# A change to a kernel

A Trainium2 kernel in Tile. Each change is traced through the code before it is run; then its result is given, and at the end why.

## The inputs

From the reference program:

~~~python
D_MODEL = 1024
BATCH = 1
SEQ = 512
DEPTH = 2
CHUNK = 64
QBLK = 128
POOL_WIDTH = D_MODEL
POOL_GROUPS = 4
POOL_GROUP = POOL_WIDTH // POOL_GROUPS
POOL_WINDOWS = (2, 4, 8, 16)
DIFF_QK_DIM = 128
DIFF_V_DIM = 2 * DIFF_QK_DIM
DIFF_HEADS = D_MODEL // DIFF_V_DIM
DIFF_QK_WIDTH = DIFF_HEADS * 2 * DIFF_QK_DIM
DIFF_V_WIDTH = DIFF_HEADS * DIFF_V_DIM
ROT_DIM = DIFF_QK_DIM // 4
ROPE_THETA = 500000.0
N_BRANCHES = 2
IN_WIDTH = POOL_WIDTH + 2 * DIFF_QK_WIDTH + DIFF_V_WIDTH + N_BRANCHES * D_MODEL
FFN_HIDDEN = -(-8 * D_MODEL // (3 * 256)) * 256
NORM_EPS = 1e-6
HEAD_DIM = 64
BRANCH_WIDTH = D_MODEL
N_BRANCH = 3
SSM_INNER = BRANCH_WIDTH
SSM_HEAD_DIM = 64
SSM_HEADS = SSM_INNER // SSM_HEAD_DIM
SSM_GROUPS = 4
SSM_HEADS_PER_GROUP = SSM_HEADS // SSM_GROUPS
SSM_STATE = 128
SSM_CONV_DIM = SSM_INNER + 2 * SSM_GROUPS * SSM_STATE
CONV_WIDTH = 4
SSD_CHUNK = 128
SWA_HEADS = BRANCH_WIDTH // HEAD_DIM
SWA_KV_HEADS = 4
SWA_GROUP = SWA_HEADS // SWA_KV_HEADS
def setup_inputs(seed=0):
    out = dict(first_inputs(seed))
    for name, value in second_inputs(seed + 1).items():
        if name != "x":
            out[name + "_2"] = value
    return out
def setup_inputs(seed=0):
    import zlib
    import numpy as np
    out = dict(_drawn_inputs(seed))
    spreads = {}
    factors = {'q_norm_g': 5.807,
     'k_norm_g': 5.933,
     'lam_k2': 4.165,
     'subln_g': 4.354,
     'pool_scale': 4.314,
     'norm2_g': 2.721,
     'conv_b_2': 41.787,
     'sinks_2': 64.0,
     'gate_bias_2': 15.19,
     'norm_w_2': 3.75,
     'd_skip_2': 64.0,
     'ssm_norm_w_2': 5.798,
     'f_bias_2': 64.0}
    for name, (base, spread) in spreads.items():
        noise = np.random.default_rng([zlib.crc32(name.encode()), seed]).standard_normal(out[name].shape)
        drawn = base * np.exp(spread * noise) if base else spread * noise
        out[name] = __import__('jax').numpy.asarray(drawn.astype(out[name].dtype))
    for name, factor in factors.items():
        out[name] = (out[name] * factor).astype(out[name].dtype)
    return out
~~~

## The kernel

This version passes the check below. Parts that the changes do not touch are left out, as marked.

~~~python
import math
from contextlib import ExitStack
import numpy as np
import concourse.bass as bass
import concourse.tile as tile
from concourse import mybir
F32 = mybir.dt.float32
F32R = mybir.dt.float32r
BF16 = mybir.dt.bfloat16
AF = mybir.ActivationFunctionType
ALU = mybir.AluOpType
AX = mybir.AxisListType.X
P = 128
S = 512
D = 1024
KT = D // P
TT = S // P
WK = 2
NG = 6
NA = 4
NT = 2
NSA = 3
EPS = 1e-6
NEG = -1e30
HID = 2816
FFN_GROUPS = ((0, 8), (8, 8), (16, 6))
def const_arrays():
    f = np.float32
    ar = np.arange(P)
    tok = (np.arange(TT)[None, :] * P + ar[:, None]).astype(f)
    def tables(theta, rot):
        inv = (f(theta) ** (-np.arange(0, rot, 2, dtype=f) / f(rot))).astype(f)
        ang = (tok[:, :, None] * inv[None, None, :]).astype(f)
        return np.cos(ang).astype(f), np.sin(ang).astype(f)
    c1, s1 = tables(500000.0, 32)
    c2, s2 = (np.tile(t.transpose(2, 1, 0).reshape(32, S), (4, 1)) for t in tables(10000.0, 64))
    chunk = np.where((ar[:, None] < 64) & (ar[None, :] >= 64), NEG, 0.0)
    causal = np.where(ar[None, :] > ar[:, None], NEG, 0.0)
    prev = np.where(ar[None, :] > ar[:, None], 0.0, NEG)
    oneh = np.zeros((P, 16))
    for h in range(16):
        oneh[h, h] = -8.0
        oneh[32 + h, h] = -8.0
    parts = [
        ("ident", np.eye(P)),
        ("triones", np.concatenate([(ar[:, None] <= ar[None, :]) * 1.0, np.ones((P, S - P))], 1)),
        ("strict", (ar[:, None] > ar[None, :]) * 1.0),
        ("chunk", np.concatenate([np.zeros((P, S - P)), chunk], 1)),
        ("band", np.concatenate([prev, causal], 1)),
        ("inv", np.broadcast_to(1.0 / (np.arange(16) + 1.0), (P, 16))),
        ("oneh", oneh),
        ("c1", c1.reshape(P, -1)),
        ("s1", s1.reshape(P, -1)),
        ("c2", c2),
        ("s2", s2),
    ]
    return {n: np.ascontiguousarray(a, dtype=f) for n, a in parts}
def offsets(parts):
    off, o = {}, 0
    for n, w in parts:
        off[n] = (o, w)
        o += w
    return off, o
CONST_COLS = [("ident", P), ("triones", S), ("oneh", 16), ("band", 2 * P),
              ("strict", P), ("c1", 64), ("s1", 64), ("inv", 16), ("chunk", S),
              ("c2", S), ("s2", S)]
CONST_OFF, CONST_N = offsets(CONST_COLS)
CONST_KEEP = CONST_OFF["strict"][0]
CONST_BLK1 = CONST_OFF["c1"][0]
CONST_SWA = CONST_OFF["c2"][0]
COL_COLS = [("n1", 16), ("n2", 16), ("nw", 16), ("fin", 8), ("pscale", 16), ("cw", 128), ("cb", 32),
            ("gb", 48), ("qg", 2), ("kg", 2), ("sub", 4), ("ssm", 16), ("lam", 8)]
COL_OFF, COL_N = offsets(COL_COLS)
ROW_COLS = [("qg", 64), ("kg", 64), ("dtf", 64), ("alog", 32), ("dskip", 32), ("sinks", 32)]
ROW_OFF, ROW_N = offsets(ROW_COLS)
def col_arrays(a):
    def cols(v):
        return v.reshape(-1, P).T
    qg, kg = a["q_norm_g"], a["k_norm_g"]
    one = np.ones((2, 32), np.float32)
    parts = {
        "n1": cols(a["norm1_g"]), "n2": cols(a["norm2_g"]), "nw": cols(a["norm_w_2"]),
        "fin": cols(a["final_norm_w_2"]), "pscale": cols(a["pool_scale"]),
        "cw": cols(a["conv_w_2"]), "cb": cols(a["conv_b_2"]), "gb": cols(a["gate_bias_2"]),
        "qg": np.concatenate([one, qg[:, 32:]], 1).T, "kg": np.concatenate([one, kg[:, 32:]], 1).T,
        "sub": cols(a["subln_g"]), "ssm": cols(a["ssm_norm_w_2"]),
# ... lines 87 to 89 left out
def row_arrays(a):
    parts = {
        "qg": a["q_norm_g"][:, :32], "kg": a["k_norm_g"][:, :32],
        "dtf": np.concatenate([a["dt_bias_2"], a["f_bias_2"]], 1),
        "alog": a["a_log_2"], "dskip": a["d_skip_2"], "sinks": a["sinks_2"],
    }
    row = np.concatenate([parts[n].reshape(-1) for n, _ in ROW_COLS])
    return np.ascontiguousarray(np.broadcast_to(row, (P, ROW_N)))
SZ = (2048, 1024, 16, 1024, 256, 256, 1024, 1024, 1024, 1024, 16, 1024, 3072)
XBC, ZA, DT, BQ, BK, BV, BZ, CQ, CK, CV, CF, CZ, GT = (int(v) for v in np.cumsum((0,) + SZ)[:-1])
# ... lines 100 to 113 left out
W_TOTAL = 2 * (1024 * 6144 + 4 * 256 * 256 + 1024 * 1024 + 1024 * 5632 + 2816 * 1024
               + 1024 * (12832 + 96) + 3 * 1024 * 1024 + 1024 * 1024)
class Kernel:
    def __init__(self, tc, x, wts, consts, colsd, rowsd, out):
        self.tc, self.nc = tc, tc.nc
        self.x_d, self.w_d, self.c_d, self.col_d, self.row_d, self.out_d = x, wts, consts, colsd, rowsd, out
        self.plan, self.woff = [], 0
    def tt(self, out, a, b, op, eng=None):
        (eng or self.nc.vector).tensor_tensor(out, a, b, op=op)
    def mul(self, out, a, b, eng=None):
        self.tt(out, a, b, ALU.mult, eng)
    def add(self, out, a, b, eng=None):
        self.tt(out, a, b, ALU.add, eng)
    def sub(self, out, a, b, eng=None):
        self.tt(out, a, b, ALU.subtract, eng)
    def ts(self, out, a, s1, op0, s2=None, op1=None, eng=None):
        e = eng or self.nc.vector
        if s2 is None:
            e.tensor_scalar(out, a, s1, None, op0=op0)
        else:
            e.tensor_scalar(out, a, s1, s2, op0=op0, op1=op1)
    def stt(self, out, a, s, b, op0, op1):
        self.nc.vector.scalar_tensor_tensor(out, a, s, b, op0=op0, op1=op1)
    def masked(self, out, nm, sc, mask, scale, init=3e38):
        self.nc.vector.tensor_tensor_reduce(out=out, in0=sc, in1=mask, scale=-scale, scalar=init,
                                            op0=ALU.add, op1=ALU.min, accum_out=nm)
    def act(self, out, a, f, **kw):
        self.nc.scalar.activation(out, a, f, **kw)
    def mm(self, out, l, r, start, stop):
        self.nc.tensor.matmul(out, l, r, start=start, stop=stop)
    def mm3(self, out, l, r, start, stop):
        self.mm(out, l[0], r[0], start, False)
        self.mm(out, l[0], r[1], False, False)
        self.mm(out, l[1], r[0], False, stop)
    def pair(self, pool, shape, tag, bufs=1):
        return [pool.tile(shape, F32R, tag=tag + n, name=tag + n, bufs=bufs) for n in "HL"]
    def split_v(self, pool, pss, n, tag):
        v = self.pair(pool, [P, TT, n], "v")
        for i, ps in enumerate(pss):
            t = pool.tile([P, 2, n], F32, tag=tag, name="vt")
            self.mul(t, ps, self.rc[:, 2 * i:2 * i + 2].unsqueeze(2).to_broadcast([P, 2, n]))
            self.split_to(*(x[:, 2 * i:2 * i + 2] for x in v), t)
        return v
    def tr(self, out, a):
        self.nc.tensor.transpose(out, a, self.ident)
    def rpow(self, out, a):
        n = a.shape[-1]
        self.tt(out, a, self.mhalf[:, :n], ALU.pow, self.nc.gpsimd)
    def col(self, name, i):
        o, _ = COL_OFF[name]
        return self.cols[:, o + i:o + i + 1]
    def row(self, name, i, n):
        o, _ = ROW_OFF[name]
        return self.rows[:, o + i * n:o + (i + 1) * n]
    def cst(self, name):
        o, n = CONST_OFF[name]
        if o >= CONST_BLK1:
            return self.consts1[:, o - CONST_BLK1:o - CONST_BLK1 + n]
        return self.consts[:, o:o + n]
    def split(self, src, scale=None):
        H = self.act_p.tile([P, S], F32R, tag="act", name="aH")
        L = self.act_p.tile([P, S], F32R, tag="act", name="aL")
        self.split_to(H, L, src, scale)
        return H, L
    def split_to(self, H, L, src, scale=None):
        if scale is None:
            self.act(H, src, AF.Copy)
            self.sub(L, src, H.bitcast(F32))
        else:
            self.act(H, src, AF.Copy, scale=scale)
            self.stt(L, src, scale, H.bitcast(F32), ALU.mult, ALU.subtract)
    def wload(self, name, idx, rows, nr, ranges, width):
# ... lines 186 to 189 left out
        raw = self.wr_p.tile([P, WK, 256], F32, tag="wr", name="wr")
        H = self.wh_p.tile([P, WK, 256], F32R, tag="wH", name="wH")
        L = self.wl_p.tile([P, WK, 256], F32R, tag="wL", name="wL")
# ... lines 193 to 197 left out
    def halves(self, name, idx, r0, nk, ranges, width=256):
        k0 = 0
        while k0 < nk:
            n = min(WK, nk - k0)
            if callable(r0):
                rows = [seg for k in range(k0, k0 + n) for seg in r0(k)]
            else:
                rows = [(r0 + k0 * P, n * P)]
            yield k0, n, self.wload(name, idx, rows, n, ranges, width)
            k0 += n
    def proj_b(self, name, idx, ranges, acts, width=256, r0=0, late=0):
        nk = len(acts)
        w = list(self.halves(name, idx, r0, nk, ranges, width))
        out = [self.ps_mm.tile([P, S], F32, tag="mm", name="mmb") for _ in range(width // P)]
        for lo, hi in ((0, nk - late), (nk - late, nk)):
            for j, ps in enumerate(out):
                sl = slice(j * P, (j + 1) * P)
                for k0, n, (H, L) in w:
# ... lines 216 to 223 left out
    def proj_a(self, name, idx, ranges, acts):
        nk = len(acts)
        w = self.early or list(self.halves(name, idx, 0, nk, ranges))
        self.early = None
        out = []
        for i in range(2):
            ps = self.ps_mm.tile([P, 2, 256], F32, tag="mm", name="mma")
# ... lines 231 to 236 left out
                        self.mm(ps[:, t], xH[:, sl], H[:, k, :], kk == 0 and t == 0, False)
                        self.mm(ps[:, t], xL[:, sl], H[:, k, :], False, False)
                        self.mm(ps[:, t], xH[:, sl], L[:, k, :], False, kk == nk - 1 and t == 1)
            out.append(ps)
        return out
    def begin_norm(self, gname, layer, quick=False):
        self.quick = quick
        self.norm = (gname, layer)
        self.xg = []
        self.acc = self.nrm_p.tile([P, S], F32, tag="acc", name="acc")
    def finish_x(self, k, x, need_split=True, store=False):
        gname, layer = self.norm
        if store:
            self.nc.sync.dma_start(self.xs_d[k], x)
        if need_split:
            self.xg.append(self.split(x, self.col(gname, layer * KT + k)))
        if k == 0:
            self.act(self.acc, x, AF.Square)
        else:
            sq = self.nrm_p.tile([P, S], F32, tag="sq", name="sq")
            self.act(sq, x, AF.Square)
            self.add(self.acc, self.acc, sq, None if self.quick else self.nc.gpsimd)
        if k == KT - 1:
            self.finish_norm()
    def finish_norm(self):
        ps = self.ps_tp.tile([P, S], F32, tag="tp", name="ssq")
        for t in range(TT):
            self.mm(ps[:, t:t + 1], self.acc[:, t * P:(t + 1) * P], self.ones[:, :1], True, True)
        ms = self.nrm_p.tile([P, TT], F32, tag="ms", name="ms")
        self.ts(ms, ps[:, :TT], 1.0 / D, ALU.mult, EPS, ALU.add)
        self.rc = self.nrm_p.tile([P, TT], F32, tag="rc", name="rc", bufs=2)
        self.rpow(self.rc, ms)
        self.rh = self.nrm_p.tile([P, TT], F32, tag="rh", name="rh", bufs=2)
        self.ts(self.rh, self.rc, 0.5, ALU.mult)
        dg = self.nrm_p.tile([P, TT, P], F32, tag="sq", name="dg")
        self.mul(dg, self.ident.unsqueeze(1).to_broadcast([P, TT, P]),
                 self.rc.unsqueeze(2).to_broadcast([P, TT, P]))
        pb = self.ps_tp.tile([P, S], F32, tag="tp", name="rB_ps")
        self.mm(pb, self.ones, dg.rearrange("p t c -> p (t c)"), True, True)
        self.rB = self.nrm_p.tile([P, S], F32, tag="rB", name="rB", bufs=2)
        self.act(self.rB, pb, AF.Copy)
    def setup(self, ctx):
        tc, nc = self.tc, self.nc
        pool = lambda n, b, **kw: ctx.enter_context(tc.tile_pool(name=n, bufs=b, **kw))
        cp = pool("const", 1)
        self.cp = cp
        self.act_p = pool("actp", 33)
        self.wr_p, self.wh_p, self.wl_p = pool("wrp", 3), pool("whp", 6), pool("wlp", 6)
        self.nrm_p = pool("nrm", 1)
        self.ps_mm = pool("psmm", 3, space=bass.MemoryType.PSUM)
        self.ps_sc = pool("pssc", 2, space=bass.MemoryType.PSUM)
        self.ps_tp = pool("pstp", 3, space=bass.MemoryType.PSUM)
        self.xs_d = nc.dram_tensor("x_mid", (KT, P, S), F32, kind="Internal").ap()
        self.cols = cp.tile([P, COL_N], F32, name="cols")
        n1 = COL_OFF["n1"][1]
        nc.sync.dma_start(self.cols[:, :n1], self.col_d[:, :n1])
        self.ones = cp.tile([P, P], F32, name="ones")
        nc.vector.memset(self.ones, 1.0)
        self.act(self.ones, self.ones, AF.Copy)
    def setup2(self, wp):
        tc, nc, cp = self.tc, self.nc, self.cp
        n1 = COL_OFF["n1"][1]
        nc.sync.dma_start(self.cols[:, n1:], self.col_d[:, n1:])
        o, n = COL_OFF["pscale"]
        self.ts(self.cols[:, o:o + n], self.cols[:, o:o + n], 0.5, ALU.mult)
        self.consts1 = wp.tile([P, CONST_SWA - CONST_BLK1], F32, name="consts1")
        nc.sync.dma_start(self.consts1, self.c_d[:, CONST_BLK1:CONST_SWA])
        self.consts = cp.tile([P, CONST_KEEP], F32, name="consts")
        nc.sync.dma_start(self.consts, self.c_d[:, :CONST_KEEP])
        self.rows = cp.tile([P, ROW_N], F32, name="rows")
        nc.sync.dma_start(self.rows, self.row_d)
        self.ident = self.cst("ident")
        self.mhalf = cp.tile([P, 16], F32, name="mhalf")
        nc.vector.memset(self.mhalf, -0.5)
        self.identb = cp.tile([P, P], BF16, name="identb")
        nc.vector.tensor_copy(self.identb, self.ident)
        self.causal = cp.tile([P, P], BF16, name="causal")
        self.strict = cp.tile([P, P], F32R, name="strictr")
        self.oneh = cp.tile([64, 16], F32R, name="onehr")
        strict = self.wr_p.tile([P, WK, 256], F32, tag="wr", name="strict")[:, 0, :P]
        nc.sync.dma_start(strict, self.c_d[:, CONST_KEEP:CONST_BLK1])
        nc.vector.tensor_copy(self.causal, self.cst("band")[:, P:])
        nc.scalar.activation(self.strict, strict, AF.Copy)
        nc.scalar.activation(self.oneh, self.cst("oneh")[:64], AF.Copy)
        o, n = COL_OFF["cw"]
        n2 = n + COL_OFF["cb"][1] + COL_OFF["gb"][1]
        self.ts(self.cols[:, o:o + n2], self.cols[:, o:o + n2], 0.5, ALU.mult)
        for l in range(2):
            o = COL_OFF["sub"][0] + 2 * l
            lam_init = 0.8 - 0.6 * math.exp(-0.3 * l)
            self.ts(self.cols[:, o:o + 2], self.cols[:, o:o + 2], 0.5 * (1.0 - lam_init), ALU.mult)
    def layer1(self, l, wp):
        nc = self.nc
        self.wp = wp
        lam_init = 0.8 - 0.6 * math.exp(-0.3 * l)
        lo = COL_OFF["lam"][0] + 4 * l
        pr = wp.tile([P, 2], F32, tag="lpr", name="lpr")
        self.mul(pr, self.cols[:, lo:lo + 4:2], self.cols[:, lo + 1:lo + 4:2])
        pl = self.ps_tp.tile([P, S], F32, tag="tp", name="lam_ps")
        self.mm(pl[:, :2], self.ones, pr, True, True)
        el = wp.tile([P, 2], F32, tag="lel", name="lel")
        self.act(el, pl[:, :2], AF.Exp)
        self.nlam = wp.tile([P, 1], F32, tag="nlam", name="nlam")
        self.ts(self.nlam, el[:, 1:2], el[:, 0:1], ALU.subtract, -lam_init, ALU.add)
        self.rot = {}
        for q in ("qg", "kg"):
            g = self.row(q, l, 32)
            A = wp.tile([P, TT, 2, 16], F32, tag="rA" + q, name="rA")
            B = wp.tile([P, TT, 2, 16], F32, tag="rB" + q, name="rBt")
# ... lines 346 to 355 left out
        r2 = wp.tile([P, TT], F32, tag="r2", name="r2")
# ... lines 357 to 368 left out
        for c in range(4):
            for j, ps in enumerate(self.proj_b("w_out", l, [(c * 256, 256)], xg_m, r0=rows)):
                n = 2 * c + j
                self.add(self.xT[:, n], ps, self.xT[:, n])
# ... lines 373 to 375 left out
        for gi, (h0, nh) in enumerate(FFN_GROUPS):
            last = gi == len(FFN_GROUPS) - 1
            hid = []
            for i in range(nh):
                c = (h0 + i) * P
                pg, pu = self.proj_b("w_ffn_in", l, [(c, P), (HID + c, P)], hn)
                t = wp.tile([P, S], F32, tag="g", name="ff_t", bufs=2)
                u = wp.tile([P, S], F32, tag="p0", name="ff_u", bufs=2)
                th = wp.tile([P, S], F32, tag="p1", name="ff_th", bufs=2)
# ... lines 385 to 390 left out
            if last:
                self.begin_norm(*(("n1", 1) if l == 0 else ("nw", 0)))
            for c in range(4):
                for j, ps in enumerate(self.proj_b("w_ffn_out", l, [(c * 256, 256)], hid, r0=h0 * P)):
                    n = 2 * c + j
                    self.add(self.xT[:, n], ps, self.xT[:, n])
                    if last:
                        self.finish_x(n, self.xT[:, n], store=l == 1)
    def qk1(self, l, h, which):
        wp, nc = self.wp, self.nc
        base = 1024 if which == "qg" else 2048
        ps = self.proj_a("w_in", l, [(base + h * 256, 256)], self.xg)
        ss = wp.tile([P, TT, 2], F32, tag="qss", name="qss", bufs=2)
        for i in range(2):
            sq = wp.tile([P, 4, P], F32, tag="qsq", name="qsq")
# ... lines 406 to 408 left out
        rq = wp.tile([P, TT, 2], F32, tag="rq", name="rq", bufs=2)
# ... lines 410 to 413 left out
        qn = wp.tile([P, TT, 2, P], F32, tag="qn", name="qn")
# ... lines 415 to 419 left out
        A, B = self.rot[which]
        m = wp.tile([P, TT, 2, 32], F32, tag="rm", name="rm")
        n = wp.tile([P, TT, 2, 32], F32, tag="rn", name="rn")
# ... lines 423 to 428 left out
        for c in range(2):
            pt = self.ps_tp.tile([P, S], F32, tag="tp", name="qT_ps")
# ... lines 431 to 436 left out
    def attn1(self, l, h):
        wp, nc = self.wp, self.nc
        q = self.qk1(l, h, "qg")
        k = self.qk1(l, h, "kg")
        ps = self.proj_a("w_in", l, [(3072 + h * 256, 256)], self.xg)
        v = self.split_v(wp, ps, 256, "qsq")
        scale = 128 ** -0.5
        on = wp.tile([P, TT, 256], F32, tag="on", name="on")
        for i in range(TT):
            N = (i + 1) * P
            mx = wp.tile([P, 2], F32, tag="mx", name="mx", bufs=3)
            sm = wp.tile([P, 2], F32, tag="sm", name="sm", bufs=3)
            pt = []
            for c in range(2):
                sc = self.ps_sc.tile([P, S], F32, tag="sc", name="sc")
                self.mm3(sc[:, :N], [t[:, i * P:N] for t in q[c]], [t[:, :N] for t in k[c]], True, True)
                p = wp.tile([P, S], F32, tag=f"p{c}", name="p", bufs=2)
                self.masked(p[:, :N], mx[:, c:c + 1], sc[:, :N], self.cst("chunk")[:, S - N:], scale)
                self.act(p[:, :N], p[:, :N], AF.Exp, bias=mx[:, c:c + 1], scale=-1.0, accum_out=sm[:, c:c + 1])
                pt.append(p)
# ... lines 457 to 460 left out
            tp = self.ps_tp.tile([P, S], F32, tag="tp", name="aT_ps")
# ... lines 462 to 465 left out
            av = self.ps_tp.tile([P, S], F32, tag="tp", name="av")
            for j in range(i + 1):
                self.mm3(av[:, :256], [t[:, j * P:(j + 1) * P] for t in aT], [t[:, j] for t in v], j == 0, j == i)
            ss = wp.tile([P, 2], F32, tag="oss", name="oss", bufs=2)
            jk = wp.tile([P, 256], F32, tag="ojk", name="ojk")
# ... lines 471 to 475 left out
        for j in range(2):
            tp = self.ps_tp.tile([P, S], F32, tag="tp", name="oT_ps")
            for t in range(TT):
                self.tr(tp[:, t * P:(t + 1) * P], on[:, t, j * P:(j + 1) * P])
            T = wp.tile([P, S], F32, tag=f"Ts{j}", name="Ts", bufs=2)
            self.act(T, tp, AF.Copy, scale=self.col("sub", 2 * l + j))
            Ts.append(T)
        return Ts
    def merge1(self, l, h, Ts):
        wp, nc = self.wp, self.nc
        rB = self.rB
        w = 2 << h
        pooled = []
        for j, ps in enumerate(self.proj_b("w_in", l, [(h * 256, 256)], self.xg)):
            u = wp.tile([P, 16 + S], F32, tag="u", name="u", bufs=2)
            nc.gpsimd.memset(u[:, :16], 0.0)
            self.mul(u[:, 16:], ps, rB)
            src = u
            sh = 1
            while sh < w:
                o = wp.tile([P, 16 + S], F32, tag="ws", name="ws", bufs=2)
                lo = 2 * sh - 1
                self.add(o[:, lo:], src[:, lo:], src[:, lo - sh:16 + S - sh], nc.gpsimd)
                src = o
                sh *= 2
            pl = wp.tile([P, S], F32, tag="g", name="pl", bufs=2)
            self.stt(pl, src[:, 16:], 1.0 / w, u[:, 16:], ALU.mult, ALU.subtract)
            self.mul(src[:, 16:16 + w], src[:, 16:16 + w], self.cst("inv")[:, :w], nc.gpsimd)
            self.sub(pl[:, :w], src[:, 16:16 + w], u[:, 16:16 + w], nc.gpsimd)
            pooled.append(self.split(pl))
        Ps = []
        for j, ps in enumerate(self.proj_b("pool_w", (l, h), [(0, 256)], pooled)):
            o = wp.tile([P, S], F32, tag=f"Ps{j}", name="Ps")
            self.act(o, ps, AF.Copy, scale=self.col("pscale", l * KT + 2 * h + j))
            Ps.append(o)
        merged = []
        for base, dst in ((4096, Ps), (5120, Ts)):
            for j, ps in enumerate(self.proj_b("w_in", l, [(base + h * 256, 256)], self.xg)):
                g = wp.tile([P, S], F32, tag="g", name="g", bufs=2)
                self.mul(g, ps, rB)
                self.act(g, g, AF.Tanh, scale=0.5)
                self.stt(dst[j], g, 1.0, dst[j], ALU.add, ALU.mult)
        for j in range(2):
            self.add(Ps[j], Ps[j], Ts[j], nc.gpsimd)
            merged.append(self.split(Ps[j]))
        return merged
    def layer2(self, l, bp):
        tc = self.tc
        self.mg = bp.tile([P, KT, S], F32, tag="mg", name="mg")
        with tc.tile_pool(name=f"br0_{l}", bufs=1) as wp:
            self.wp = wp
            y = self.branch_ssm(l, bp)
        with tc.tile_pool(name=f"gate_{l}", bufs=NG) as gp:
            self.mix(l, 0, y, gp)
            for i, branch in ((1, self.branch_swa), (2, self.branch_fox)):
                with tc.tile_pool(name=f"br{i}_{l}", bufs=1) as wp:
                    self.wp = wp
                    y = branch(l, bp)
                self.mix(l, i, y, gp)
            return self.out2(l, gp)
    def mix(self, l, i, y, gp):
        gate = {}
        ahead = NG // 2
        for c in range(4 + ahead):
            if c < 4:
                gate[c] = ([gp.tile([P, S], F32, tag="G", name="G") for _ in range(2)] if i else
                           [self.mg[:, 2 * c], self.mg[:, 2 * c + 1]])
                self.gates(l, i, c, gate[c])
            if c >= ahead:
                self.project(l, i, c - ahead, y, gate[c - ahead])
    def out2(self, l, gp):
        merged = []
        for n in range(KT):
            merged.append(self.split(self.mg[:, n], 0.5))
        self.begin_norm(*(("nw", 1) if l == 0 else ("fin", 0)), quick=l == 1)
        xs = []
        for c in range(4):
            for j, ps in enumerate(self.proj_b("w_out_2", l, [(c * 256, 256)], merged)):
                n = 2 * c + j
                if l == 0:
                    x = gp.tile([P, S], F32, tag="G", name="x")
                else:
                    x = self.act_p.tile([P, S], F32, tag="act", name="x")
                self.nc.sync.dma_start(x, self.xs_d[n])
                xs.append(x)
                self.add(x, ps, x)
                self.finish_x(n, x, need_split=l == 0, store=l == 0)
        return xs
    def branch_ssm(self, l, bp):
        self.steps2(l, bp)
        return [t for g in range(4) for t in self.mamba(l, g)]
    def branch_swa(self, l, bp):
        self.nsink = self.wp.tile([P, 32], F32, tag="nsink", name="nsink")
        o, n = ROW_OFF["sinks"]
        self.ts(self.nsink, self.rows[:, o:o + n], -1.0, ALU.mult)
        self.rope_tables()
        self.swa_kv(l)
        return [t for pr in range(2) for t in self.swa(l, pr)]
    def branch_fox(self, l, bp):
        self.fox_cum(l)
        return [t for g in range(4) for t in self.fox(l, g)]
    def gates(self, l, i, c, dst):
        for j, ps in enumerate(self.proj_b("w_in_2", l, [(GT + i * D + c * 256, 256)], self.xg)):
            self.mul(dst[j], ps, self.rB)
            self.act(dst[j], dst[j], AF.Tanh, scale=0.5, bias=self.col("gb", (l * 3 + i) * KT + 2 * c + j))
    def project(self, l, i, c, y, gate):
        r0 = 0
        if i == 1:
            r0 = lambda k: [((k // 4 * 8 + k % 4) * 64, 64), ((k // 4 * 8 + 4 + k % 4) * 64, 64)]
        for j, ps in enumerate(self.proj_b("w_proj_2", (l, i), [(c * 256, 256)], y, r0=r0)):
            n = 2 * c + j
            self.stt(gate[j], gate[j], 1.0, ps, ALU.add, ALU.mult)
            if i:
                self.add(self.mg[:, n], self.mg[:, n], gate[j], self.nc.gpsimd)
    def steps2(self, l, bp):
        wp, nc = self.wp, self.nc
        ps, = self.proj_b("w_in_2", l, [(DT, 16), (CF, 16)], self.xg, width=P)
        raw = wp.tile([P, S], F32, tag="xs", name="raw", bufs=2)[:32]
        self.mul(raw, ps[:32], self.rB[:32])
        tp = self.ps_tp.tile([P, S], F32, tag="tp", name="dt_ps")
        for t in range(TT):
            nc.tensor.transpose(tp[:, t * 32:(t + 1) * 32], raw[:, t * P:(t + 1) * P], self.ident[:32, :32])
        x = wp.tile([P, TT, 32], F32, tag="dtx", name="dtx")
        self.add(x, tp[:, :128].rearrange("p (t h) -> p t h", t=TT),
                 self.row("dtf", l, 32).unsqueeze(1).to_broadcast([P, TT, 32]))
        u = wp.tile([P, TT, 32], F32, tag="dtu", name="dtu")
        z = wp.tile([P, TT, 32], F32, tag="dtz", name="dtz")
        w = wp.tile([P, TT, 32], F32, tag="dtw", name="dtw")
# ... lines 604 to 613 left out
        dt = wp.tile([P, TT, 16], F32, tag="dt", name="dt")
        self.ts(dt, x[:, :, :16], 0.0, ALU.max)
        self.stt(dt, u[:, :, :16], 2.0, dt, ALU.mult, ALU.add)
        lf = bp.tile([P, TT, 64], F32, tag="lf", name="lf")
# ... lines 618 to 621 left out
        a = wp.tile([P, 16], F32, tag="sa", name="sa")
        self.act(a, self.row("alog", l, 16), AF.Exp)
        ad = wp.tile([P, TT, 16], F32, tag="ad", name="ad")
        self.stt(ad, dt, -1.0, a.unsqueeze(1).to_broadcast([P, TT, 16]), ALU.mult, ALU.mult)
        aH = wp.tile([P, TT, 16], F32R, tag="aH", name="adH")
        aL = wp.tile([P, TT, 16], F32R, tag="aL", name="adL")
        self.split_to(aH, aL, ad)
        tp = self.ps_tp.tile([P, S], F32, tag="tp", name="ecum_ps")
# ... lines 630 to 632 left out
        ec = wp.tile([P, 2, TT, 16], F32, tag="ec", name="ec")
        self.act(ec.rearrange("p u t h -> p (u t h)"), tp[:, :128], AF.Exp)
        self.dt, self.aH, self.aL, self.ecum, self.dec, self.lf = dt, aH, aL, ec[:, 0], ec[:, 1], lf
    def conv(self, l, ps, ti, out):
        wp, nc = self.wp, self.nc
        u = wp.tile([P, 4 + S], F32, tag="cu", name="cu", bufs=2)
        nc.gpsimd.memset(u[:, :4], 0.0)
        self.mul(u[:, 4:], ps, self.rB)
        a = wp.tile([P, S], F32, tag="ca", name="ca", bufs=2)
        cw = lambda j: self.col("cw", (l * 4 + j) * 16 + ti)
        self.act(a, u[:, 4:], AF.Identity, scale=cw(3), bias=self.col("cb", l * 16 + ti))
        for j in range(3):
            self.stt(a, u[:, 1 + j:1 + j + S], cw(j), a, ALU.mult, ALU.add)
        self.act(out, a, AF.Tanh)
        self.stt(out, out, 1.0, a, ALU.add, ALU.mult)
    def mamba(self, l, g):
        wp, nc = self.wp, self.nc
# ... lines 650 to 652 left out
        xdt = wp.tile([P, TT, 256], F32, tag="xdt", name="xdt", bufs=2)
        y = wp.tile([P, TT, 256], F32, tag="y", name="y", bufs=2)
        pss = self.proj_b("w_in_2", l, [(XBC + g * 256, 256)], self.xg)
        dsk = self.row("dskip", l, 16)
        for j, ps in enumerate(pss):
            xs = wp.tile([P, S], F32, tag="xs", name="xs", bufs=2)
            self.conv(l, ps, 2 * g + j, xs)
            tp = self.ps_tp.tile([P, S], F32, tag="tp", name="xs_ps")
# ... lines 661 to 670 left out
        bmT = wp.tile([P, S], F32, tag="bmT", name="bmT", bufs=2)
        cmT = wp.tile([P, S], F32, tag="cmT", name="cmT", bufs=2)
        self.conv(l, pss[0], 8 + g, bmT)
        self.conv(l, pss[1], 12 + g, cmT)
        tp = self.ps_tp.tile([P, S], F32, tag="tp", name="bm_ps")
        for t in range(TT):
            self.tr(tp[:, t * P:(t + 1) * P], bmT[:, t * P:(t + 1) * P])
        bm = wp.tile([P, TT, P], F32, tag="bm", name="bm", bufs=2)
        self.act(bm.rearrange("p t n -> p (t n)"), tp, AF.Copy)
        z = wp.tile([P, TT, 256], F32, tag="z", name="z", bufs=2)
        for i, ps in enumerate(self.proj_a("w_in_2", l, [(ZA + g * 256, 256)], self.xg)):
            for t in range(2):
                self.act(z[:, 2 * i + t], ps[:, t], AF.Tanh, scale=self.rh[:, 2 * i + t:2 * i + t + 1])
# ... lines 684 to 686 left out
        ss = wp.tile([P, TT, 2], F32, tag="gss", name="gss", bufs=2)
        prev = None
        for c in range(TT):
            cs = slice(c * P, (c + 1) * P)
            Ms = []
            for nm, src in (("MH", self.aH), ("ML", self.aL)):
                M = wp.tile([P, 4, P], F32R, tag=nm, name=nm)
                self.mul(M, tri4, src[:, c, h0:h0 + 4].bitcast(F32).unsqueeze(2).to_broadcast([P, 4, P]), nc.gpsimd)
                Ms.append(M)
            seg = self.ps_sc.tile([P, S], F32, tag="sc", name="seg")
            for i, M in enumerate(Ms):
                self.mm(seg, self.strict, M.rearrange("p h l -> p (h l)"), i == 0, i == 1)
            E = wp.tile([P, 4, P], F32, tag="E", name="E", bufs=2)
            self.act(E.rearrange("p h l -> p (h l)"), seg, AF.Exp)
            cb = self.ps_tp.tile([P, S], F32, tag="tp", name="cb")
            self.mm(cb[:, :P], bmT[:, cs], cmT[:, cs], True, True)
            cbm = wp.tile([P, P], F32, tag="cbm", name="cbm", bufs=2)
            self.mul(cbm, cb[:, :P], tri)
            G = wp.tile([P, 4, P], F32, tag="G", name="G", bufs=2)
            self.mul(G, E, cbm.unsqueeze(1).to_broadcast([P, 4, P]))
            yp = self.ps_sc.tile([P, S], F32, tag="sc", name="yp")
            for h in range(4):
                self.mm(yp[:, h * 64:(h + 1) * 64], G[:, h], xdt[:, c, h * 64:(h + 1) * 64], True, True)
            if c:
                self.mm(yp[:, 256:], cmT[:, cs], prev, True, True)
                yo = wp.tile([P, 256], F32, tag="yo", name="yo", bufs=2)
# ... lines 713 to 715 left out
            if c < TT - 1:
                xw = wp.tile([P, 256], F32, tag="xw", name="xw")
                self.mul(xw.rearrange("p (h d) -> p h d", h=4), xdt[:, c].rearrange("p (h d) -> p h d", h=4),
                         E[:, :, P - 1:P].to_broadcast([P, 4, 64]), nc.gpsimd)
                st = self.ps_tp.tile([P, S], F32, tag="tp", name="st")
                self.mm(st[:, :256], bm[:, c], xw, True, True)
                new = wp.tile([P, 256], F32, tag="prev", name="prev", bufs=2)
                if c:
                    self.mul(new.rearrange("p (h d) -> p h d", h=4), prev.rearrange("p (h d) -> p h d", h=4),
                             b4(self.dec[:, c, h0:h0 + 4]), nc.gpsimd)
                    self.add(new, st[:, :256], new)
                else:
                    self.act(new, st[:, :256], AF.Copy)
                prev = new
            self.add(y[:, c], yp[:, :256], y[:, c])
            self.stt(y[:, c], y[:, c], self.rh[:, c:c + 1], z[:, c], ALU.mult, ALU.mult)
            jk = wp.tile([P, 256], F32, tag="yo", name="jk", bufs=2)
# ... lines 733 to 737 left out
        for j in range(2):
            tp = self.ps_tp.tile([P, S], F32, tag="tp", name="yT_ps")
# ... lines 740 to 743 left out
    def rope_tables(self):
        self.rope = []
        for n in ("c2", "s2"):
            t = self.wp.tile([P, S], F32, tag="r" + n, name="r" + n)
            o, w = CONST_OFF[n]
            self.nc.sync.dma_start(t, self.c_d[:, o:o + w])
            self.mul(t, t, self.rB, self.nc.gpsimd)
            self.rope.append(t)
    def rope_split(self, pss):
        wp = self.wp
        c, s = self.rope
        out = []
        for a, b, op in ((0, 1, ALU.subtract), (1, 0, ALU.add)):
            m = wp.tile([P, S], F32, tag="m", name="m")
            n = wp.tile([P, S], F32, tag="n", name="n")
# ... lines 759 to 765 left out
    def gather(self, dst, row, parts, part, h):
        for k in range(2):
            self.nc.sync.dma_start(dst[row + 32 * k:row + 32 * k + 32].bitcast(F32),
                                   parts[k][part][32 * h:32 * h + 32].bitcast(F32))
    def swa_kv(self, l):
        wp = self.wp
        cols = [(BK + kv * 64 + 32 * k, 32) for k in range(2) for kv in range(4)]
        r = self.rope_split(self.proj_b("w_in_2", l, cols, self.xg))
        self.kH = [wp.tile([P, S], F32R, tag=f"kH{i}", name="kH") for i in range(4)]
        self.kL = [wp.tile([P, S], F32R, tag=f"kL{i}", name="kL") for i in range(2)]
# ... lines 776 to 779 left out
        self.v = wp.tile([P, TT, 256], F32, tag="v", name="v")
        for i, ps in enumerate(self.proj_a("w_in_2", l, [(BV, 256)], self.xg)):
            self.mul(self.v[:, 2 * i:2 * i + 2], ps,
                     self.rc[:, 2 * i:2 * i + 2].unsqueeze(2).to_broadcast([P, 2, 256]))
    def swa(self, l, pr):
        wp, nc = self.wp, self.nc
        out = []
        for jp in range(2):
# ... lines 788 to 791 left out
            A = [wp.tile([P, 2, S], F32R, tag="A", name="A", bufs=NSA) for _ in range(2)]
# ... lines 793 to 796 left out
            zr = [(BZ + (h + j) * 64, 64) for j in range(2) for h in (ha, hb)]
            for j, ps in enumerate(self.proj_b("w_in_2", l, zr, self.xg)):
                ws.append(self.silu_b(ps, j, "n"))
            ts_ = [wp.tile([P, S], F32, tag=f"t{j}", name="t") for j in range(2)]
            for i in range(TT):
                N = P if i == 0 else 256
# ... lines 803 to 805 left out
                for kv in range(2):
                    h0 = 8 * pr + 4 * kv + 2 * jp
                    sc = self.ps_sc.tile([P, 2, 256], F32, tag="sc", name="sc")
                    for j in range(2):
                        lq = A[kv][:, j, i * P:(i + 1) * P]
                        hs = slice(64 * kv, 64 * kv + 64)
                        o = sc[:, j, :N]
                        self.mm(o, lq, self.kH[2 * pr + kv][:, k0:k0 + N], j == 0, False)
                        self.mm(o, lq[hs], self.kL[pr][hs, k0:k0 + N], False, j == 1)
                    st = wp.tile([P, 3, 2], F32, tag="st", name="st", bufs=4)
                    nm, es, sm = (st[:, k] for k in range(3))
                    sk = self.row("sinks", l, 16)[:, h0:h0 + 2]
                    p = wp.tile([P, 2, 256], F32, tag="p", name="p", bufs=3)
                    for j in range(2):
                        h = l * 16 + h0 + j
                        self.masked(p[:, j, :N], nm[:, j:j + 1], sc[:, j, :N], self.cst("band")[:, 2 * P - N:], 0.125,
                                    self.nsink[:, h:h + 1])
                        self.act(p[:, j, :N], p[:, j, :N], AF.Exp, scale=-1.0,
# ... lines 824 to 830 left out
                    tp = self.ps_tp.tile([P, 2, 2, P], F32, tag="tp", name="pT_ps")
# ... lines 832 to 834 left out
                    t = wp.tile([P, 2, 2, P], F32, tag="pT", name="pT", bufs=2)
                    self.act(t[:, :nb], tp[:, :nb], AF.Copy)
                    pT.append(t)
                av = self.ps_tp.tile([P, 2, P], F32, tag="tp", name="av")
# ... lines 839 to 848 left out
    def silu_b(self, ps, j, tag="th"):
        wp = self.wp
        zr = wp.tile([P, S], F32, tag=f"w{j}", name="zr", bufs=2)
        th = wp.tile([P, S], F32, tag=tag, name="th")
        self.mul(zr, ps, self.rB)
        self.act(th, zr, AF.Tanh, scale=0.5)
        self.stt(zr, th, 1.0, zr, ALU.add, ALU.mult)
        return zr
    def fox_cum(self, l):
        wp, nc = self.wp, self.nc
        ps = self.ps_tp.tile([64, S], F32, tag="tp", name="cum_ps")
        tri = self.cst("triones")
        for t in range(TT):
            self.mm(ps[:, t * P:], self.lf[:, t], tri[:, :S - t * P], t == 0, t == TT - 1)
        hl = wp.tile([64, S], F32R, tag="cumHL", name="cumHL")
        tmp = wp.tile([64, S], F32R, tag="th", name="cumH")
        self.act(tmp, ps, AF.Copy)
        self.act(hl[:32], ps[:32], AF.Copy)
        self.sub(hl[32:], ps[32:], tmp[32:].bitcast(F32))
        self.cum = hl
    def fox_qk(self, l, c):
        wp, nc = self.wp, self.nc
        A, B1 = [], []
        for which, ps in zip("qk", self.proj_b("w_in_2", l, [(CQ + c, P), (CK + c, P)], self.xg)):
            t = wp.tile([P, S], F32, tag="t", name="qk")
            tH = wp.tile([P, S], F32R, tag="tH", name="qkH")
            if which == "q":
                tL = wp.tile([P, S], F32R, tag="tL", name="qL")
            else:
                tL = wp.tile([P, S], F32R, tag="B2", name="kL", bufs=2)
            self.mul(t, ps, self.rB)
            self.split_to(tH, tL, t)
            for h in range(2):
                hs = slice(64 * h, 64 * h + 64)
                os = slice(64 - 64 * h, 128 - 64 * h)
                tag, other, dst = ("A", tL, A) if which == "q" else ("B1", tH, B1)
                d = wp.tile([P, S], F32R, tag=tag, name=tag, bufs=NA)
                nc.sync.dma_start(d[hs].bitcast(F32), tH[hs].bitcast(F32))
                nc.sync.dma_start(d[os].bitcast(F32), other[hs].bitcast(F32))
                dst.append(d)
        return A, B1, tL
    def fox(self, l, g):
        wp, nc = self.wp, self.nc
        c0 = g * 256
        v = wp.tile([P, TT, 256], F32, tag="v", name="v")
        for i, ps in enumerate(self.proj_a("w_in_2", l, [(CV + c0, 256)], self.xg)):
            self.mul(v[:, 2 * i:2 * i + 2], ps,
                     self.rc[:, 2 * i:2 * i + 2].unsqueeze(2).to_broadcast([P, 2, 256]))
        ws = [self.silu_b(ps, j) for j, ps in enumerate(self.proj_b("w_in_2", l, [(CZ + c0, 256)], self.xg))]
        out = []
        for j in range(2):
            A, B1, kL = self.fox_qk(l, c0 + j * P)
            CB = []
            for h in range(2):
                hd = 4 * g + 2 * j + h
                cb = self.ps_tp.tile([P, S], F32, tag="tp", name="cumB_ps")
                self.mm(cb, self.oneh[:, hd:hd + 1].to_broadcast([64, P]), self.cum, True, True)
                CB.append(wp.tile([P, S], F32, tag="CB", name="CB", bufs=2))
                self.act(CB[h], cb, AF.Copy)
            y = wp.tile([P, S], F32, tag=f"y{j}", name="y")
            for i in range(TT):
                N = (i + 1) * P
                pTs = []
                for h in range(2):
                    sc = self.ps_sc.tile([P, S], F32, tag="sc", name="sc")
                    lq = A[h][:, i * P:N]
                    self.mm(sc[:, :N], lq, B1[h][:, :N], True, False)
                    hs = slice(64 * h, 64 * h + 64)
                    self.mm(sc[:, :N], A[h][hs, i * P:N], kL[hs, :N], False, False)
                    self.mm(sc[:, i * P:N], self.identb, self.causal, False, True)
                    st = wp.tile([P, 3], F32, tag="st", name="st", bufs=4)
                    p = wp.tile([P, S], F32, tag="p", name="p", bufs=3)
                    self.masked(p[:, :N], st[:, 0:1], sc[:, :N], CB[h][:, :N], 0.125)
                    self.act(p[:, :N], p[:, :N], AF.Exp, bias=st[:, 0:1], scale=-1.0, accum_out=st[:, 1:2])
                    nc.vector.reciprocal(st[:, 2:3], st[:, 1:2])
                    self.ts(p[:, :N], p[:, :N], st[:, 2:3], ALU.mult)
                    tp = self.ps_tp.tile([P, S], F32, tag="tp", name="pT_ps")
                    for b in range(i + 1):
                        self.tr(tp[:, b * P:(b + 1) * P], p[:, b * P:(b + 1) * P])
                    pT = wp.tile([P, S], F32, tag="pT", name="pT", bufs=NT)
                    self.act(pT[:, :N], tp[:, :N], AF.Copy)
                    pTs.append(pT)
                av = self.ps_tp.tile([P, P], F32, tag="tp", name="av")
                for b in range(i + 1):
                    for h in range(2):
                        hh = 2 * j + h
                        self.mm(av[64 * h:64 * h + 64], v[:, b, hh * 64:(hh + 1) * 64],
                                pTs[h][:, b * P:(b + 1) * P], b == 0, b == i)
                o = slice(i * P, N)
                self.stt(y[:, o], av, 0.5, ws[j][:, o], ALU.mult, ALU.mult)
            out.append(self.split(y))
        return out
def body(tc, x, wts, consts, colsd, rowsd, out, stop=None):
    k = Kernel(tc, x, wts, consts, colsd, rowsd, out)
    with ExitStack() as ctx:
        k.setup(ctx)
        with tc.tile_pool(name="blk1", bufs=1) as wp:
            k.xT = wp.tile([P, KT, S], F32, name="xT")
            k.begin_norm("n1", 0, quick=True)
            first = k.halves("w_in", 0, 0, KT, [(1024 + 3 * 256, 256)])
            k.early = []
            for i in range(KT):
                tc.nc.sync.dma_start(k.xT[:, i], x[:, i])
                if i in (0, 2, 4):
                    k.early.append(next(first))
            k.setup2(wp)
            for i in range(KT):
                k.finish_x(i, k.xT[:, i])
                if i == 1:
                    k.early.append(next(first))
            for l in range(2):
                k.layer1(l, wp)
                if stop == l + 1:
                    for i in range(KT):
                        tc.nc.sync.dma_start(out[:, i], k.xT[:, i])
                    return k
        with tc.tile_pool(name="blk2", bufs=1) as bp:
            for l in range(2):
                xs = k.layer2(l, bp)
                if stop == l + 3:
                    for i in range(KT):
                        tc.nc.sync.dma_start(out[:, i], k.xs_d[i] if l == 0 else xs[i])
                    return k
            for i in range(KT):
                k.stt(xs[i], xs[i], k.col("fin", i), k.rB, ALU.mult, ALU.mult)
                tc.nc.sync.dma_start(out[:, i], xs[i])
    return k
def arrays_of(inputs):
    a = {n: np.asarray(v, dtype=np.float32) for n, v in inputs.items()}
    c = const_arrays()
    x = np.ascontiguousarray(a["x"][0].T.reshape(KT, P, S).transpose(1, 0, 2))
    cst = np.ascontiguousarray(np.concatenate([c[n] for n, _ in CONST_COLS], 1))
    return a, {"xt": x, "consts": cst, "cols": col_arrays(a), "rows": row_arrays(a)}
def kernel(**inputs):
    import concourse.bacc as _bacc
    from concourse.bass_utils import run_bass_kernel_spmd as _run
    a, arrays = arrays_of(inputs)
    nc = _bacc.Bacc("TRN2", target_bir_lowering=False, num_devices=1)
    dram = {n: nc.dram_tensor(n, v.shape, F32, kind="ExternalInput").ap() for n, v in arrays.items()}
    wts = nc.dram_tensor("wts", (W_TOTAL,), F32, kind="ExternalInput").ap()
    out = nc.dram_tensor("out", (P, KT, S), F32, kind="ExternalOutput").ap()
    with tile.TileContext(nc, schedule_with_timeline_sim=True) as tc:
        k = body(tc, dram["xt"], wts, dram["consts"], dram["cols"], dram["rows"], out)
    arrays["wts"] = pack_weights(k.plan, a, W_TOTAL)
    r = _run(nc, [arrays], core_ids=[0])
    y = np.asarray(r.results[0]["out"])
    return np.ascontiguousarray(y.transpose(1, 0, 2).reshape(D, S).T)[None]
~~~

## The check

Each version is built for the chip and then run in the instruction-level simulator with its race detector on. The run must end, and the outputs must be finite and agree with the reference within bounds. A version can fail by a data race, a semaphore race, a deadlock, NaN or inf, wrong values, a read of memory that it has not written, or a refusal by the build. The simulator fills memory that was never written with NaN and refuses most reads of bytes that still belong to an earlier tile. Tile gives a tile its slot at its first write; tiles of one tag take their slots in the order in which the code first writes them, while other ready work may be reordered; a deadlock over slots is found when the kernel is built.

## Change 1, to the kernel above

~~~diff
--- before.py
+++ after.py
@@ -16,10 +16,12 @@
 KT = D // P
 TT = S // P
 WK = 2
-NG = 6
-NA = 4
+NG = 8
+NA = 3
 NT = 2
-NSA = 3
+PS1 = (4, 2, 2)
+PS2 = (3, 2, 3)
+NSA = 2
 EPS = 1e-6
 NEG = -1e30
 HID = 2816
@@ -283,9 +285,6 @@
         self.act_p = pool("actp", 33)
         self.wr_p, self.wh_p, self.wl_p = pool("wrp", 3), pool("whp", 6), pool("wlp", 6)
         self.nrm_p = pool("nrm", 1)
-        self.ps_mm = pool("psmm", 3, space=bass.MemoryType.PSUM)
-        self.ps_sc = pool("pssc", 2, space=bass.MemoryType.PSUM)
-        self.ps_tp = pool("pstp", 3, space=bass.MemoryType.PSUM)
         self.xs_d = nc.dram_tensor("x_mid", (KT, P, S), F32, kind="Internal").ap()
         self.cols = cp.tile([P, COL_N], F32, name="cols")
         n1 = COL_OFF["n1"][1]
@@ -293,6 +292,9 @@
         self.ones = cp.tile([P, P], F32, name="ones")
         nc.vector.memset(self.ones, 1.0)
         self.act(self.ones, self.ones, AF.Copy)
+    def psum(self, ctx, mm, sc, tp):
+        self.ps_mm, self.ps_sc, self.ps_tp = (
+            ctx.enter_context(self.tc.tile_pool(name="ps", bufs=n, space=bass.MemoryType.PSUM)) for n in (mm, sc, tp))
     def setup2(self, wp):
         tc, nc, cp = self.tc, self.nc, self.cp
         n1 = COL_OFF["n1"][1]
@@ -901,7 +903,7 @@
             CB = []
             for h in range(2):
                 hd = 4 * g + 2 * j + h
-                cb = self.ps_tp.tile([P, S], F32, tag="tp", name="cumB_ps")
+                cb = self.ps_sc.tile([P, S], F32, tag="sc", name="cumB_ps")
                 self.mm(cb, self.oneh[:, hd:hd + 1].to_broadcast([64, P]), self.cum, True, True)
                 CB.append(wp.tile([P, S], F32, tag="CB", name="CB", bufs=2))
                 self.act(CB[h], cb, AF.Copy)
@@ -942,7 +944,8 @@
     k = Kernel(tc, x, wts, consts, colsd, rowsd, out)
     with ExitStack() as ctx:
         k.setup(ctx)
-        with tc.tile_pool(name="blk1", bufs=1) as wp:
+        with tc.tile_pool(name="blk1", bufs=1) as wp, ExitStack() as pc:
+            k.psum(pc, *PS1)
             k.xT = wp.tile([P, KT, S], F32, name="xT")
             k.begin_norm("n1", 0, quick=True)
             first = k.halves("w_in", 0, 0, KT, [(1024 + 3 * 256, 256)])
@@ -962,7 +965,8 @@
                     for i in range(KT):
                         tc.nc.sync.dma_start(out[:, i], k.xT[:, i])
                     return k
-        with tc.tile_pool(name="blk2", bufs=1) as bp:
+        with tc.tile_pool(name="blk2", bufs=1) as bp, ExitStack() as pc:
+            k.psum(pc, *PS2)
             for l in range(2):
                 xs = k.layer2(l, bp)
                 if stop == l + 3:
~~~

### Trace

1. The diff in order.
 - Constants: `NG` 6→8, `NA` 4→3, `NSA` 3→2, and new tuples `PS1 = (4, 2, 2)` and `PS2 = (3, 2, 3)`. These touch tag "G" in the gate pool and `ahead` in `mix`, tags "A" and "B1" in `fox_qk`, and tag "A" in `swa`.
 - `setup`: the three PSUM pools (3, 2 and 3 banks) are no longer opened.
 - New method `psum`: opens three PSUM pools, all named "ps", and binds `ps_mm`, `ps_sc`, `ps_tp`.
 - `fox`: `cb` moves from pool `ps_tp`, tag "tp", to `ps_sc`, tag "sc".
 - `body`: each block gets an `ExitStack` `pc` and a `psum` call, with `PS1` for blk1 and `PS2` for blk2.

2. Names first. `k.psum(pc, *PS1)` gives ctx=pc, mm=4, sc=2, tp=2. The generator yields three pools in the order of `(mm, sc, tp)`, and unpacking takes exactly three. Is any PSUM pool read before it is bound? `setup` does DMA, memset and an activation on `self.ones`; none uses PSUM. `k.psum` is the first statement of the block, before `begin_norm`, `halves` and `finish_x`. The first PSUM use is `finish_norm`, reached from `finish_x` at k=7. In blk2 `k.psum(pc, *PS2)` precedes `layer2`. Every PSUM name is bound in time.

3. Bank count. The tiles of tags "mm", "sc" and "tp" in the printed lines are at most 512 F32 = 2 KiB, one bank each ("av" as [P,P] or [P,2,P] is padded). blk1: 4+2+2 = 8. blk2: 3+2+3 = 8. The Trainium skill's PSUM page gives 8 banks of 2 KiB per partition, so each set fits alone. Are both sets ever open together? `pc` is the last context of each `with`, so it closes at the end of blk1, tp, sc, mm in reverse order, and then `wp` closes. blk2 opens afterwards. They never overlap.

4. Does a PSUM tile live across the boundary? The last blk1 PSUM users are the `w_ffn_out` projections and `finish_norm` for ("nw", 0). What survives, `rc`, `rh`, `rB` in `nrm_p` and `xg` in `act_p` among it, is not in PSUM. `rB` is written by `self.act(self.rB, pb, AF.Copy)`, which reads `pb` from the old pool. A blk2 matmul may reuse a blk1 bank under a new tag: bank 3, if pools are laid in order, goes from mm to sc. Tile tracks the accesses and releases of each tile and supplies the semaphores, including for a slot whose pool has closed; the br0, br1 and br2 pools depend on the same tracking. No bank conflict follows.

5. Do two "tp" slots suffice in blk1, where there were three? `finish_norm`: `ps` is read by `ms`, then `pb` is written from `dg`, which depends on `ms`; one live at a time is enough. `lam_ps` is read by `el`. In `attn1` row i, `tp` (aT_ps) feeds `aT`, then `av` is accumulated from `aT`. `av`'s matmuls need `aT`, not a third bank. Row i+1's aT_ps takes a slot freed by an earlier tile, whose readers precede it in code. The oT_ps loop: each tp is read by one `self.act(T, tp, ...)`. In `qk1`, `pt` is one per c; its evacuation is in left-out lines, but the next loops' pt could only wait on an earlier reader. No printed loop holds three tp tiles before consuming one.

6. "mm" in blk1 grows to four. `proj_b` makes `width // P` = 2 tiles and `proj_a` 2; four is more room. blk2 keeps three.

7. `cb` in "sc", two slots. Per j in `fox`: h=0 writes `cb` in slot 0, then `self.act(CB[0], cb, AF.Copy)` frees it; h=1 uses slot 1. Row i=0 h=0 then takes slot 0. Can CB's own slots close a cycle? CB has bufs=2. For j=1, CB[0] waits for the j=0 row 3 `masked` read of CB[0]. That read needs j=0's sc tile, first written before j=1's cb in tag order, so it holds a slot earlier than cb. Its reader chain does not need cb. With j=1, cb h=1 likewise waits on j=0's CB[1] reader. Every wait points backward; no cycle. Shape [P,S] F32 fits the tag, and the matmul fills 512 columns on all 128 rows with start True, so nothing stale is read.

8. `NA = 3`. Per j, `fox_qk` writes two "A" then two "B1", each fully: `d[hs]` and `d[os]` are rows 64h..64h+63 and the complement. j=0: A slots 0, 1. j=1: slot 2, then slot 0, which waits for the reads of A[0] in rows 0..3 of j=0. Those reads need A, B1 and kL of j=0, all loaded before on the sync queue, so a blocked DMA does not hold them back. Next g: slots 1, 2, freed by j=0's A[1] and the previous j=1's A[0]. B1 runs alike. Could the blocked DMA hold a later weight load that j=0 needs? j=0's remaining work uses `v`, `ws`, `CB`, already loaded in code order. At most two A tiles are needed together, so three suffice.

9. `NSA = 2`. `A = [... for _ in range(2)]` per jp takes both slots. Readers are `lq = A[kv][:, j, ...]` in the same jp. jp=1's two tiles wait for jp=0's score matmuls at i=3, which are earlier and depend on nothing of jp=1. The writes in lines 793 to 796 are left out; the printed list names only these two per jp. Overlap is lost, not order.

10. `NG = 8`: `ahead` = 4, the loop runs c=0..7. For i=1: c=0..3 write eight G tiles, all eight slots; c=4 runs `project` 0 on gate[0], up to c=7 on gate[3]. No project comes before its gates, and no ninth tile is asked for before a release. Middle: c=3 writes tiles 6, 7. At i=2 c=0, tiles take slots 0, 1, waiting on the i=1 `self.add(self.mg...)`, earlier in code. For i=0 the gates write `mg[:, 0..7]` directly, then project c multiplies `gate[j]` with ps in place; each slice is written by its gates first. In `out2`, l=0 makes eight x in "G", reusing mix 2's slots in order.

11. Space, in bytes per partition. G: 8−6 = 2 tiles of 2048 = +4096. br1 open with it: one A tile of 2·512·4 = 4096 less. br2: one A and one B1 of 2048 each less = −4096. Net zero in both nests. br0 is closed before the gate pool opens, and during `out2` no branch pool is open.

12. Is the repeated pool name "ps" a fault? Tile names already repeat ("aH", "sc"), and tags differ per pool, and the handles are separate objects. The printed code does not settle how the builder treats equal pool names; this is a small remaining doubt.

13. Weighing: no fault is reached in the printed lines. The riskiest new access is `cb` sharing the two "sc" banks; `self.act(CB[h], cb, AF.Copy)` frees each one and depends only on earlier readers. The forecast is a pass, with the doubt on the pool name and the left-out swa lines.

Verdict before the run: it passes the check (chance of passing: 86 in 100).

### Result

The version passed the check.

## Why change 1 passed

A near version deadlocked:

~~~text
DeadlockException: Deadlock detected!
Tile G_22735 (needed by I-22811, InstTensorTensor from kernel.py::124) is waiting for a slot of tag 'G' (without tag= or offset=, a tile's tag is its name) of pool 'gate_0' (bufs=6); all of that tag's slots are held by G_22495, G_22496, G_22575, G_22576, G_22655, G_22656.
Tile mmb_22839 (needed by I-22841, InstMatmult from kernel.py::145) is waiting for a slot of tag 'mm' of pool 'ps' (bufs=2); all of that tag's slots are held by mmb_22761, mmb_22762.
[cut]
~~~

From that version to this one:

~~~diff
--- before.py
+++ after.py
@@ -17,10 +17,10 @@
 TT = S // P
 WK = 2
-NG = 6
-NA = 4
+NG = 8
+NA = 3
 NT = 2
 PS1 = (4, 2, 2)
-PS2 = ((3, 2, 3),(3, 2, 3),(2, 3, 3))
-NSA = 3
+PS2 = (3, 2, 3)
+NSA = 2
 EPS = 1e-6
 NEG = -1e30
@@ -525,16 +525,15 @@
         tc = self.tc
         self.mg = bp.tile([P, KT, S], F32, tag="mg", name="mg")
-        with ExitStack() as gc:
-            for i, branch in enumerate((self.branch_ssm, self.branch_swa, self.branch_fox)):
-                with ExitStack() as pc:
-                    self.psum(pc, *PS2[i])
-                    if i == 1:
-                        gp = gc.enter_context(tc.tile_pool(name=f"gate_{l}", bufs=NG))
-                    with tc.tile_pool(name=f"br{i}_{l}", bufs=1) as wp:
-                        self.wp = wp
-                        y = branch(l, bp)
-                    self.mix(l, i, y, gp if i else None)
-                    if i == 2:
-                        return self.out2(l, gp)
+        with tc.tile_pool(name=f"br0_{l}", bufs=1) as wp:
+            self.wp = wp
+            y = self.branch_ssm(l, bp)
+        with tc.tile_pool(name=f"gate_{l}", bufs=NG) as gp:
+            self.mix(l, 0, y, gp)
+            for i, branch in ((1, self.branch_swa), (2, self.branch_fox)):
+                with tc.tile_pool(name=f"br{i}_{l}", bufs=1) as wp:
+                    self.wp = wp
+                    y = branch(l, bp)
+                self.mix(l, i, y, gp)
+            return self.out2(l, gp)
     def mix(self, l, i, y, gp):
         gate = {}
@@ -905,5 +904,5 @@
             for h in range(2):
                 hd = 4 * g + 2 * j + h
-                cb = self.ps_tp.tile([P, S], F32, tag="tp", name="cumB_ps")
+                cb = self.ps_sc.tile([P, S], F32, tag="sc", name="cumB_ps")
                 self.mm(cb, self.oneh[:, hd:hd + 1].to_broadcast([64, P]), self.cum, True, True)
                 CB.append(wp.tile([P, S], F32, tag="CB", name="CB", bufs=2))
@@ -967,5 +966,6 @@
                         tc.nc.sync.dma_start(out[:, i], k.xT[:, i])
                     return k
-        with tc.tile_pool(name="blk2", bufs=1) as bp:
+        with tc.tile_pool(name="blk2", bufs=1) as bp, ExitStack() as pc:
+            k.psum(pc, *PS2)
             for l in range(2):
                 xs = k.layer2(l, bp)
~~~

The easiest place to break was `mix`. With `NG = 6`, `ahead = NG // 2` is 3, so at c=3 `self.gates` asks for a seventh G tile before `self.project` for c=0 has released the first.

The near version's message shows that state. Its six holders run from G_22495 to G_22656, two per c for c=0..2, and G_22735 is the first of c=3. The pool has `bufs=2` for 'mm', which is the third entry of its `PS2`, so this is likely branch i=2. The c=3 gates hold mmb_22761 and mmb_22762 until their G tiles get slots. A slot frees only when project 0 has run, and mmb_22839, likely project 0's first tile, waits for an 'mm' slot. Neither can move.

Here `NG = 8` makes `ahead` 4: eight G tiles fit all gates of one `mix`, and projects begin at c=4. `PS2 = (3, 2, 3)` also leaves a third 'mm' bank. The original kernel ran `NG = 6` and was protected by that third bank alone: project 0's first tile could take it and release a G slot. `NG = 8` with two 'mm' banks is not run.

The rule, from the message and the code: a slot wait must not need work that itself waits behind the held slots.

On a chip. No chip run of this version is shown, and a pass in the simulator leaves that open.

The trace in hindsight. Step 10 decided it: "no ninth tile is asked for before a release". Recounted, c=0..3 take 2·4 = 8 tiles, and projects 0 to 3 follow at c=4..7. Step 6 kept "mm" at three in blk2 but did not tie it to the gates. Step 13 named `cb` as the riskiest access; the near run points to G and 'mm' instead. One detail of step 8 is false: `kL` is not loaded on the sync queue, since `self.split_to(tH, tL, t)` computes it; it is still written before the blocked DMA in code order, so the step's conclusion stands. The result settles step 12's doubt: three pools named "ps" are accepted. It also bears out step 9, whose writes to A lie in left-out lines, and step 4, which assumed that Tile orders bank reuse after a pool closes.

To carry over. When a change alters the buffers of a look-ahead loop or the PSUM split under it, count the tiles taken before the first release, together with the PSUM tiles their writers hold meanwhile, and check that the releasing work can still get a slot.
